# Depthwise-conv stage: tap weights held resident in bf16, a third gathered input buffer, and a new order of GLU and conv units

A Trainium2 kernel in raw Bass for eight cores, reviewed for correctness before it was run.

## The reference

~~~python
import jax, jax.numpy as jnp
from jax import lax
import numpy as np
D_MODEL = 2048
BATCH = 4
SEQ = 2048
DEPTH = 1
DEC_BATCH = 128
DEC_SEQ = 4
PAST_LEN = 16384
PAGE_SIZE = 128
CHUNK = 128
HEAD_DIM_A = 128
D_A = D_MODEL
H_A = D_A // HEAD_DIM_A
D_B = D_MODEL
K_CONV = 31
D_FF = 5632
EPS = 1e-6
SPLITS = (D_A, 2 * D_A, 2 * D_A + D_B, 2 * D_A + 2 * D_B, 2 * D_A + 2 * D_B + D_MODEL)
D_IN = 2 * D_A + 2 * D_B + 2 * D_MODEL
kernel_name = "hybrid_gmlp_conformer_conv_decode_step"
def rms_norm(x, g):
    xf = x.astype(jnp.float32)
    y = xf * lax.rsqrt(jnp.mean(xf * xf, axis=-1, keepdims=True) + EPS)
    return (y * g.astype(jnp.float32)).astype(x.dtype)
def layer_norm(x, g, b):
    xf = x.astype(jnp.float32)
    mu = jnp.mean(xf, axis=-1, keepdims=True)
    var = jnp.mean(jnp.square(xf - mu), axis=-1, keepdims=True)
    y = (xf - mu) * lax.rsqrt(var + EPS)
    return (y * g.astype(jnp.float32) + b.astype(jnp.float32)).astype(x.dtype)
def swiglu_ffn(x, w_gu, w_down):
    gate, up = jnp.split(x @ w_gu, 2, axis=-1)
    return (jax.nn.silu(gate) * up) @ w_down
def chunk_spatial_gating(u, v, w_s, b_s):
    n, t, _ = v.shape
    n_chunks = -(-t // CHUNK)
    pad = n_chunks * CHUNK - t
    vp = jnp.pad(v, ((0, 0), (0, pad), (0, 0)))
    vc = vp.reshape(n, n_chunks, CHUNK, H_A, HEAD_DIM_A)
    mask = jnp.tril(jnp.ones((CHUNK, CHUNK), dtype=w_s.dtype))
    w = w_s * mask[None]
    s = jnp.einsum('hij,ncjhd->ncihd', w, vc) + b_s.T[None, None, :, :, None]
    s = s.reshape(n, n_chunks * CHUNK, D_A)[:, :t]
    return u * s
def token_mixer(h, conv_prev, w_in, w_s, b_s, ln_v_g, ln_v_b, w_pa,
                w_dw, b_dw, ln_c_g, ln_c_b, w_pb, w_out):
    t = h.shape[1]
    p = h @ w_in
    ua, va, glu_a, glu_b, gate_a, gate_b = jnp.split(p, SPLITS, axis=-1)
    u = jax.nn.gelu(ua)
    v = layer_norm(jax.nn.gelu(va), ln_v_g, ln_v_b)
    y_a = chunk_spatial_gating(u, v, w_s, b_s) @ w_pa
    last_len = t - CHUNK * ((t - 1) // CHUNK)
    v_state = v[:, t - last_len:]
    g = glu_a * jax.nn.sigmoid(glu_b)
    gpad = jnp.concatenate([conv_prev.astype(g.dtype), g], axis=1)
    c = lax.conv_general_dilated(gpad, w_dw[:, None, :].astype(g.dtype), (1,), 'VALID',
                                 dimension_numbers=('NWC', 'WIO', 'NWC'),
                                 feature_group_count=D_B) + b_dw
    c = jax.nn.silu(layer_norm(c, ln_c_g, ln_c_b))
    y_b = c @ w_pb
    conv_state = gpad[:, -(K_CONV - 1):]
    m = jax.nn.sigmoid(gate_a) * y_a + jax.nn.sigmoid(gate_b) * y_b
    return m @ w_out, v_state, conv_state
def decoder_layer(x, conv_prev, ffn1_norm, ffn1_w_gu, ffn1_w_down, mix_norm, w_in, w_s, b_s,
                  ln_v_g, ln_v_b, w_pa, w_dw, b_dw, ln_c_g, ln_c_b, w_pb, w_out,
                  ffn2_norm, ffn2_w_gu, ffn2_w_down):
    x = x + 0.5 * swiglu_ffn(rms_norm(x, ffn1_norm), ffn1_w_gu, ffn1_w_down)
    mix, v_state, conv_state = token_mixer(rms_norm(x, mix_norm), conv_prev, w_in, w_s, b_s,
                                           ln_v_g, ln_v_b, w_pa, w_dw, b_dw, ln_c_g, ln_c_b,
                                           w_pb, w_out)
    x = x + mix
    x = x + 0.5 * swiglu_ffn(rms_norm(x, ffn2_norm), ffn2_w_gu, ffn2_w_down)
    return x, v_state, conv_state
def setup_inputs(seed: int = 0) -> dict:
    key = jax.random.key(seed)
    ks = jax.random.split(key, 24)
    f32 = jnp.float32
    def nrm(k, shape, scale):
        return jax.random.normal(k, shape, f32) * scale
    def gain(k, shape):
        return 1.0 + 0.02 * jax.random.normal(k, shape, f32)
    L = DEPTH
    return {
        "x_prompt": nrm(ks[0], (BATCH, SEQ, D_MODEL), 1.0),
        "x_sample": nrm(ks[1], (DEC_BATCH, DEC_SEQ, D_MODEL), 1.0),
        "cache_conv": nrm(ks[2], (L, DEC_BATCH, K_CONV - 1, D_B), 0.5),
        "ffn1_norm": gain(ks[3], (L, D_MODEL)),
        "ffn1_w_gu": nrm(ks[4], (L, D_MODEL, 2 * D_FF), D_MODEL ** -0.5),
        "ffn1_w_down": nrm(ks[5], (L, D_FF, D_MODEL), D_FF ** -0.5),
        "mix_norm": gain(ks[6], (L, D_MODEL)),
        "w_in": nrm(ks[7], (L, D_MODEL, D_IN), D_MODEL ** -0.5),
        "w_s": nrm(ks[8], (L, H_A, CHUNK, CHUNK), CHUNK ** -0.5),
        "b_s": gain(ks[9], (L, H_A, CHUNK)),
        "ln_v_g": gain(ks[10], (L, D_A)),
        "ln_v_b": nrm(ks[11], (L, D_A), 0.02),
        "w_pa": nrm(ks[12], (L, D_A, D_MODEL), D_A ** -0.5),
        "w_dw": nrm(ks[13], (L, K_CONV, D_B), K_CONV ** -0.5),
        "b_dw": nrm(ks[14], (L, D_B), 0.02),
        "ln_c_g": gain(ks[15], (L, D_B)),
        "ln_c_b": nrm(ks[16], (L, D_B), 0.02),
        "w_pb": nrm(ks[17], (L, D_B, D_MODEL), D_B ** -0.5),
        "w_out": nrm(ks[18], (L, D_MODEL, D_MODEL), D_MODEL ** -0.5),
        "ffn2_norm": gain(ks[19], (L, D_MODEL)),
        "ffn2_w_gu": nrm(ks[20], (L, D_MODEL, 2 * D_FF), D_MODEL ** -0.5),
        "ffn2_w_down": nrm(ks[21], (L, D_FF, D_MODEL), D_FF ** -0.5),
        "final_norm": gain(ks[22], (D_MODEL,)),
    }
def reference(x_prompt, x_sample, cache_conv, ffn1_norm, ffn1_w_gu, ffn1_w_down, mix_norm,
              w_in, w_s, b_s, ln_v_g, ln_v_b, w_pa, w_dw, b_dw, ln_c_g, ln_c_b, w_pb, w_out,
              ffn2_norm, ffn2_w_gu, ffn2_w_down, final_norm):
    xp, xs = x_prompt, x_sample
    vp_list, vs_list, cp_list, cs_list = [], [], [], []
    for l in range(DEPTH):
        params = (ffn1_norm[l], ffn1_w_gu[l], ffn1_w_down[l], mix_norm[l], w_in[l], w_s[l], b_s[l],
                  ln_v_g[l], ln_v_b[l], w_pa[l], w_dw[l], b_dw[l], ln_c_g[l], ln_c_b[l], w_pb[l],
                  w_out[l], ffn2_norm[l], ffn2_w_gu[l], ffn2_w_down[l])
        zero_conv = jnp.zeros((xp.shape[0], K_CONV - 1, D_B), dtype=xp.dtype)
        xp, v_p, c_p = decoder_layer(xp, zero_conv, *params)
        xs, v_s, c_s = decoder_layer(xs, cache_conv[l], *params)
        vp_list.append(v_p)
        vs_list.append(v_s)
        cp_list.append(c_p)
        cs_list.append(c_s)
    y_prompt = rms_norm(xp, final_norm)
    y_sample = rms_norm(xs, final_norm)
    chunk_v_prompt = jnp.stack(vp_list)
    chunk_v_sample = jnp.stack(vs_list)
    conv_state_prompt = jnp.stack(cp_list)
    conv_state_sample = jnp.stack(cs_list)
    return (y_prompt, y_sample, chunk_v_prompt, chunk_v_sample, conv_state_prompt, conv_state_sample)
~~~

## The kernel before

This version passed the check below.

Parts that the change does not touch are left out, as marked.

~~~python
import numpy as np
import concourse.bass as bass
import concourse.mybir as mybir
from concourse.bass_utils import run_bass_kernel_spmd
F32 = mybir.dt.float32
BF16 = mybir.dt.bfloat16
AF = mybir.ActivationFunctionType
ALU = mybir.AluOpType
D = 2048
KC = 16
DFF = 5632
NT = 1118
NB = 1088
EPS = 1e-6
ENGS = ["pe", "act", "dve", "pool", "sp"]
SEG_A = [(0, 364), (364, 364), (728, 390)]
SEG_B = [(0, 364), (364, 364), (728, 360)]
XOFF = [0, 23296, 46592]
PV_F1, PV_MIX, PV_F2, PV_FIN, PV_LCG, PV_LCB, PV_LVG, PV_LVB = range(8)
PV_BDW = 8 * 16
NPV = 8 * 16 + 64
NSLOT = 4
SLOT_B = 8192
SKEW = 3
OFF_PV = 0
OFF_ONES = OFF_PV + NPV * 4
OFF_EPS = OFF_ONES + 256
OFF_WST = OFF_EPS + 16
OFF_MS = OFF_WST + 4096
OFF_MSKC = OFF_MS + 2048
OFF_VST = OFF_MSKC + 128
OFF_MV = OFF_VST + 1728
OFF_RS = OFF_MV + 80
OFF_NM = OFF_RS + 48
OFF_SLOTS = 9280
assert OFF_NM + 48 <= OFF_SLOTS
OFF_A = OFF_SLOTS + NSLOT * SLOT_B
OFF_V = OFF_A
OFF_US = OFF_A + 36864
OFF_B = OFF_A + 71680
OFF_T = OFF_B + 71552
T_BYTES = 27520
ARENA_B = OFF_T + T_BYTES
class Plan:
    def __init__(self):
        self.q = {e: [] for e in ENGS}
        self.n = {e: 0 for e in ENGS}
        self.waited = {e: {} for e in ENGS}
        self.dcnt = {}
        self.needed = {e: set() for e in ENGS}
    def wait(self, eng, ev):
        if ev is None:
            return
        k, v = ev
        if self.waited[eng].get(k, 0) >= v:
            return
# ... lines 57 to 60 left out
    def op(self, eng, fn, deps=()):
# ... lines 62 to 65 left out
        return (eng, self.n[eng])
    def dma(self, eng, out, in_, semkey, deps=()):
        for d in deps:
            self.wait(eng, d)
        c = self.dcnt.get(semkey, 0) + 16
        self.dcnt[semkey] = c
        self.q[eng].append(("dma", out, in_, semkey))
        return (semkey, c)
    def last(self, eng):
        return (eng, self.n[eng]) if self.n[eng] > 0 else None
class Ring:
    def __init__(self, items):
        self.items = items
# ... lines 79 to 86 left out
def build_program():
    nc = bass.Bass("TRN2", target_bir_lowering=False)
    def din(name, shape):
        return nc.dram_tensor(name, shape, F32, kind="ExternalInput").ap()
    def dout(name, shape):
        return nc.dram_tensor(name, shape, F32, kind="ExternalOutput").ap()
    xin = [din("xin%d" % s, [128, KC, SEG_A[s][1]]) for s in range(3)]
    cache = din("cache", [16, 30, D])
    cachep = din("cachep", [128, KC, 4, 128])
    pv_d = din("pv", [128, NPV])
    mskc_d = din("mskc", [128, 32])
    wp_d = din("wp", [128, KC, 144])
    maskt_d = din("maskt", [128, 128])
    masks_d = din("masks", [94, 64])
    wst_d = din("wst", [128, 16, 128])
    wcol_d = din("wcol", [94, 16, 4])
    bsr_d = din("bsr", [1, D])
    lnvg_d = din("lnvg", [1, D])
# ... lines 105 to 117 left out
    vsamp_o = dout("vsamp", [64, D])
    cst_o = dout("cst", [128, KC, 94])
    csso_o = dout("csso", [16, 26, D])
    xsp = [nc.dram_tensor("xsp%d" % s, [128, KC, SEG_A[s][1]], F32, kind="Internal").ap() for s in range(3)]
    gd = nc.dram_tensor("gd", [KC, 128, 4, 280], BF16, kind="Internal").ap()
    cd = nc.dram_tensor("cd", [KC, 128, 4, 272], BF16, kind="Internal").ap()
    P = Plan()
    with nc.sbuf_tensor("arena", [128, ARENA_B // 4], F32) as arena, \
            nc.psum_tensor("ps", [128, 8, 512], F32) as ps:
        def view(off, shape, dt=F32):
            esz = 4 if dt == F32 else 2
            n = int(np.prod(shape))
            a = arena[:, off // 4:(off + n * esz) // 4]
            if dt != F32:
                a = a.bitcast(dt)
            if len(shape) == 2:
                a = a.rearrange("p (a b) -> p a b", a=shape[0])
            elif len(shape) == 3:
                a = a.rearrange("p (a b c) -> p a b c", a=shape[0], b=shape[1])
            return a
        PV = view(OFF_PV, [NPV])
        ONES = view(OFF_ONES, [128], BF16)
        EPSV = view(OFF_EPS, [4])
        WST = view(OFF_WST, [16, 128], BF16)
        MS = view(OFF_MS, [16, 64], BF16)
        MSKC = view(OFF_MSKC, [32])
        VST = view(OFF_VST, [9, 48])
        MV = view(OFF_MV, [9, 2])
        RS = view(OFF_RS, [9])
        NM = view(OFF_NM, [9])
        slots = [view(OFF_SLOTS + i * SLOT_B, [4096], BF16) for i in range(NSLOT)]
        X1 = [view(OFF_A + XOFF[s], [KC, SEG_A[s][1]]) for s in range(3)]
        X2 = [view(OFF_B + XOFF[s], [KC, SEG_B[s][1]]) for s in range(3)]
        H = view(OFF_B, [KC, NT], BF16)
        HID1 = view(OFF_B + 35776, [11, NT], BF16)
        CN = view(OFF_B + 35776, [KC, NB], BF16)
        H2 = view(OFF_US, [KC, NB], BF16)
        HID2 = view(OFF_A, [11, NB], BF16)
        V = view(OFF_V, [9, D], BF16)
        MM_ = view(OFF_V, [KC, NB], BF16)
        US = view(OFF_US, [KC, NB], BF16)
        RSTD = view(OFF_T, [1120])
        SQR = Ring([view(OFF_T + 4480 + i * 784, [392], BF16) for i in range(4)])
        TMPS = Ring([view(OFF_T + 7616 + i * 1568, [392]) for i in range(3)])
        banks = Ring([ps[:, b, :] for b in range(6)])
        stat_banks = Ring([ps[:, b, :] for b in (6, 7)])
        wring = Ring(slots)
        def mm(out, lhsT, rhs, start, stop, deps=()):
            return P.op("pe", lambda e: e.matmul(out, lhsT, rhs, start=start, stop=stop), deps)
        def act(out, in_, func, deps=(), **kw):
# ... lines 168 to 180 left out
        def pvc(g, k):
            return PV[:, g * 16 + k:g * 16 + k + 1]
        def wload(src, n, after=()):
            idx, slot, free = wring.get()
            ev = P.dma("pool", slot[:, 0:n], src, "w%d" % idx, deps=free + list(after))
            return idx, slot, ev
        def wk(slot):
            return slot[:, 0:4096].rearrange("p (k n) -> p k n", n=256)
# ... lines 189 to 192 left out
        def load_tokens(s):
            for g in range(4):
                x_ev[(s, g)] = P.dma("sp", X1[s][:, 4 * g:4 * g + 4, :], xin[s][:, 4 * g:4 * g + 4, :],
                                     "x%d_%d" % (s, g))
        load_tokens(0)
        ev_pv = P.dma("sp", PV, pv_d, "c_pv")
        load_tokens(1)
        load_tokens(2)
        def rms_steps(gidx, Xs, Hout, segs, s, xdep, out):
# ... lines 202 to 207 left out
            def step(k):
                def run():
                    if k == 0:
                        bi, bk, bfree = stat_banks.get()
                        st["bank"] = (bi, bk)
                        for q in range(3):
                            square(q)
                    else:
                        bfree = []
                    if k + 3 < KC:
# ... lines 218 to 224 left out
            def finish():
# ... lines 226 to 230 left out
                for k in range(KC):
                    o = Hout[:, k, x0:x0 + n] if Hout is not None else Xs[s][:, k, 0:n]
                    out[(s, k)] = stt(o, Xs[s][:, k, 0:n], pvc(gidx, k), RSTD[:, x0:x0 + n], ALU.mult, ALU.mult,
                                      deps=[er, ev_pv])
# ... lines 235 to 238 left out
        def ffn(w_gu, w_dn, segs, Hv, HID, Xs, hready, seg_steps, tail_steps, dn_seg, x_final, hook):
            hid = {}
            hid_free = {0: None, 1: None, 2: None}
            def unit(slot, lev, jj, s, steps):
                x0, n = segs[s]
                W = wk(slot)
# ... lines 245 to 247 left out
                for k in range(KC):
                    lg = mm(bg[:, 0:n], W[:, k, 0:128], Hv[:, k, x0:x0 + n], k == 0, k == KC - 1,
                            deps=[lev, hready[(s, k)]] + (gfree if k == 0 else []))
                ti, tmp, tfree = TMPS.get()
                ea = act(tmp[:, 0:n], bg[:, 0:n], AF.Silu, deps=[lg] + tfree)
                banks.release(gi_, [ea])
                run_steps(steps, 3)
                for k in range(KC):
                    lu = mm(bu[:, 0:n], W[:, k, 128:256], Hv[:, k, x0:x0 + n], k == 0, k == KC - 1,
                            deps=(ufree if k == 0 else []))
                ed = tt(HID[:, jj, x0:x0 + n], tmp[:, 0:n], bu[:, 0:n], ALU.mult, deps=[ea, lu, hid_free[s]])
                banks.release(ui_, [ed])
# ... lines 260 to 263 left out
            def down(W, m, mi, s, lev):
# ... lines 265 to 267 left out
                for jj in range(11):
                    ld = mm(bk[:, 0:n], W[:, jj, mi * 128:(mi + 1) * 128], HID[:, jj, x0:x0 + n], jj == 0, jj == 10,
                            deps=[lev, hid[s]] + (bfree if jj == 0 else []))
                ed = stt(Xs[s][:, m, 0:n], bk[:, 0:n], 0.5, Xs[s][:, m, 0:n], ALU.mult, ALU.add, deps=[ld])
                banks.release(bi, [ed])
                hid_free[s] = ld
                return ld, ed
            for gi in range(4):
                if gi == 0:
# ... lines 277 to 279 left out
                    for s in range(3):
                        for jj in range(SKEW):
                            wi, slot, lev = held[jj]
                            lu = unit(slot, lev, jj, s, seg_steps.get(s + 1, []) if s < 2 else [])
                            if s == 2:
                                wring.release(wi, [lu])
                        if s < 2:
                            run_steps(seg_steps.get(s + 1, []), 99)
                for jj in range(SKEW if gi == 0 else 0, 11):
                    wi, slot, lev = wload(w_gu[gi * 11 + jj], 4096)
                    lu = None
                    for s in range(3):
                        lu = unit(slot, lev, jj, s, [])
                    wring.release(wi, [lu])
                nm = 8 if gi < 3 else 8 - dn_seg
                for mp in range(nm):
                    wi, slot, lev = wload(w_dn[gi * 8 + mp], 2816)
                    W = slot[:, 0:2816].rearrange("p (j n) -> p j n", n=256)
                    ld = None
                    for mi in range(2):
                        for s in range(3):
                            ld, ed = down(W, mp * 2 + mi, mi, s, lev)
                            if gi == 3:
                                x_final[(s, mp * 2 + mi)] = ed
                    wring.release(wi, [ld])
                hook("g", gi)
                if gi == 3:
# ... lines 307 to 309 left out
                    for s in range(3):
                        for (mp, wi, slot, lev) in held:
                            W = slot[:, 0:2816].rearrange("p (j n) -> p j n", n=256)
# ... lines 313 to 317 left out
                            if s == 2:
                                wring.release(wi, [ld])
                        if s > 0:
                            run_steps(tail_steps[s - 1], 99)
                        hook("s", s)
        h1 = {}
        steps1 = {s: rms_steps(PV_F1, X1, H, SEG_A, s, lambda s_, k: x_ev[(s_, k // 4)], h1) for s in range(3)}
        x1f = {}
        hm = {}
        stepsm = {s: rms_steps(PV_MIX, X1, H, SEG_A, s, lambda s_, k: x1f[(s_, k)], hm) for s in range(3)}
        sp_ev = {}
        DN_SEG = 3
        cst = {}
        def hook1(what, i):
            if what == "w":
                return [] if i == 0 else [x_ev[(i - 1, 3)]]
            if what == "g" and i == 0:
                o = OFF_T + 12320
                WSTT = view(o, [16, 128])
                MT = view(o + 8192, [128])
                MSK = view(o + 8704, [64])
                WCOL = view(o + 8960, [16, 4])
                g_ev = P.last("pe")
                c_ev = None
                for dst, src in ((MSKC, mskc_d), (MT, maskt_d), (MSK[0:94], masks_d), (WCOL[0:94], wcol_d),
                                 (WSTT, wst_d)):
                    c_ev = P.dma("sp", dst, src, "c1", deps=[g_ev])
                cst["ev"] = c_ev
                cst["v"] = (WSTT, MT, MSK, WCOL)
                P.dma("sp", csso_o, cache[:, 4:30, :], "o_csso")
            if what == "g" and i == 1:
                WSTT, MT, MSK, WCOL = cst["v"]
                tt(WST, WSTT, MT.unsqueeze(1).to_broadcast([128, 16, 128]), ALU.mult, deps=[cst["ev"]])
                cst["done"] = tt(MS[0:94].rearrange("p h (i s) -> p h i s", s=16),
                                 WCOL[0:94].unsqueeze(3).to_broadcast([94, 16, 4, 16]),
                                 MSK[0:94].rearrange("p (i s) -> p i s", s=16).unsqueeze(1)
                                 .to_broadcast([94, 16, 4, 16]), ALU.mult)
            if what == "g" and i == 3:
                m1 = 16 - 2 * DN_SEG
                for s in range(3):
                    sp_ev[(s, 0)] = P.dma("sp", xsp[s][:, 0:m1, :], X1[s][:, 0:m1, :], "xsa%d" % s,
                                          deps=[x1f[(s, m1 - 1)]])
            if what == "s":
                m1 = 16 - 2 * DN_SEG
                sp_ev[(i, 1)] = P.dma("sp", xsp[i][:, m1:16, :], X1[i][:, m1:16, :], "xsb%d" % i,
                                      deps=[x1f[(i, 15)]])
            return []
        run_steps(steps1[0], 99)
        ffn(w_gu1, w_dn1, SEG_A, H, HID1, X1, h1, {1: steps1[1], 2: steps1[2]}, stepsm, DN_SEG, x1f, hook1)
        o = OFF_US
        WD = []
        for _i in range(2):
            WD.append(view(o, [4, 9, 128], BF16)); o += 9216
        CNPR = Ring([view(o + i * 2176, [4, 272], BF16) for i in range(2)]); o += 4352
        WPR = Ring([view(o + i * 576, [144]) for i in range(3)]); o += 1728
        GS = [view(o + i * 1024, [4, 8, 16], BF16) for i in range(3)]; o += 3072
        GPB = [view(o + i * 2240, [4, 280], BF16) for i in range(2)]; o += 4480
        assert o <= OFF_US + 34816
        TSR = Ring([view(OFF_T + 7616 + i * 1568, [392]) for i in range(3)])
        GP = [view(OFF_T + 12320 + i * 2240, [4, 280], BF16) for i in range(3)]
        GTF = [view(OFF_T + 19040 + i * 376, [94]) for i in range(2)]
        e_gpz = None
        for i in range(3):
            e_gpz = memset(GP[i][:, 0:2, 0:1], 0.0, deps=[cst["done"]])
        gp_free = [[], [], []]
        gtf_free = [[], []]
        gpb_free = [[], []]
        gs_free = [[], [], []]
        wd_free = [[], []]
        gl = {}
        sh = {}
        x1_dead = []
        def glu_unit(c, slot, lev, s, steps):
            x0, n = SEG_A[s]
            W = wk(slot)
            bbi, bb, bbfree = banks.get()
            ai, ba, afree = banks.get()
            lb = la = None
            for k in range(KC):
                lb = mm(bb[:, 0:n], W[:, k, 128:256], H[:, k, x0:x0 + n], k == 0, k == KC - 1,
                        deps=[lev, hm[(s, k)]] + (bbfree if k == 0 else []))
            ti, tsg, tfree = TSR.get()
            ea = act(tsg[:, 0:n], bb[:, 0:n], AF.Sigmoid, deps=[lb] + tfree)
            banks.release(bbi, [ea])
            run_steps(steps, 3)
            for k in range(KC):
                la = mm(ba[:, 0:n], W[:, k, 0:128], H[:, k, x0:x0 + n], k == 0, k == KC - 1,
                        deps=(afree if k == 0 else []))
            G = GP[c % 3]
            np_ = n if s < 2 else 296
            q0 = 8 + x0 // 4
            eg = tt(G[:, :, q0:q0 + np_ // 4].rearrange("p r q -> p q r"),
                    tsg[:, 0:np_].rearrange("p (q r) -> p q r", r=4),
                    ba[:, 0:np_].rearrange("p (q r) -> p q r", r=4), ALU.mult, deps=[ea, la] + gp_free[c % 3])
            if s == 2:
                tt(G[:, :, 264:280], tsg[:, 296:360].rearrange("p (r s) -> p r s", s=16),
                   ba[:, 296:360].rearrange("p (r s) -> p r s", s=16), ALU.mult)
                tt(G[:, 2:4, 0:1], tsg[:, 360:362].rearrange("p (r s) -> p r s", s=1),
                   ba[:, 360:362].rearrange("p (r s) -> p r s", s=1), ALU.mult)
                tt(G[:, :, 1:8].rearrange("p r q -> p q r"), tsg[:, 362:390].rearrange("p (q r) -> p q r", r=4),
                   ba[:, 362:390].rearrange("p (q r) -> p q r", r=4), ALU.mult)
                eg = tt(GTF[c % 2], tsg[:, 266:360], ba[:, 266:360], ALU.mult, deps=gtf_free[c % 2])
                gl[c] = eg
            banks.release(ai, [eg])
            TSR.release(ti, [eg])
            run_steps(steps, 3)
            return la
        def glu_out(c):
            ev = P.dma("sp", gd[c], GP[c % 3], "gw%d" % (c % 3), deps=[gl[c]])
            gp_free[c % 3] = [ev]
            od = P.dma("sp", cst_o[:, c, :], GTF[c % 2], "o_cst%d" % (c % 2))
            gtf_free[c % 2] = [od]
            r = None
            for j in range(4):
                r = P.dma("sp", GPB[c % 2][32 * j:32 * j + 32], gd[c].rearrange("(g c) j n -> j c g n", g=4)[j],
                          "gr%d" % (c % 2), deps=[ev] + gpb_free[c % 2] + x1_dead)
            sh[c] = r
        def conv_weights(c):
            wi, wp, wfree = WPR.get()
            wev = P.dma("sp", wp, wp_d[:, c, :], "wp%d" % wi, deps=wfree + x1_dead)
            e = None
            for h in range(2):
                e = tt(WD[c % 2][:, 2 * h:2 * h + 2].rearrange("p g b (i c) -> p (g b i) c", c=32),
                       MSKC.unsqueeze(1).to_broadcast([128, 72, 32]),
                       wp[:, 72 * h:72 * h + 72].unsqueeze(2).to_broadcast([128, 72, 32]), ALU.mult,
                       deps=[wev] + wd_free[c % 2] + x1_dead)
            WPR.release(wi, [e])
            gsev = P.dma("pool", GS[c % 3], cachep[:, c].rearrange("p g (q s) -> p g q s", s=16), "gs%d" % (c % 3),
                         deps=gs_free[c % 3] + x1_dead)
            return e, gsev
        cw = {}
        cn_ev = {}
        def conv(c):
            e_w, e_gs = cw[c]
            ci, cnp, cfree = CNPR.get()
            ev = ls = None
            Wd, G, S = WD[c % 2], GPB[c % 2], GS[c % 3]
            for g in range(4):
                bi, bk, bfree = banks.get()
                for b in range(9):
                    mm(bk[:, 0:256], Wd[:, g, b, :], G[:, g, b:b + 256], b == 0, b == 8,
                       deps=[e_w, sh[c]] + (bfree if b == 0 else []))
                for b in range(9):
                    rhs = S[:, g, b, :] if b < 8 else G[:, g, 264:280]
                    ls = mm(bk[:, 256:272], Wd[:, g, b, :], rhs, b == 0, b == 8, deps=[e_gs])
                ev = act(cnp[:, g, :], bk[:, 0:272], AF.Identity, deps=[ls] + cfree,
                         bias=PV[:, PV_BDW + 4 * c + g:PV_BDW + 4 * c + g + 1], scale=1.0)
                banks.release(bi, [ev])
            wd_free[c % 2] = [ls]
            gpb_free[c % 2] = [ls]
            gs_free[c % 3] = [ls]
            wv = P.dma("sp", cd[c], cnp, "cw%d" % ci, deps=[ev])
            CNPR.release(ci, [wv])
            r = None
            for g in range(4):
                r = P.dma("sp", CN[32 * g:32 * g + 32, c].rearrange("p (i n) -> p i n", n=272),
                          cd[c].rearrange("(i c) g n -> g c i n", i=4)[g], "cr%d" % (c % 4), deps=[wv])
            cn_ev[c] = r
        held = [wload(w_glu[c], 4096) for c in range(SKEW)]
        for s in range(3):
            for c in range(SKEW):
                wi, slot, lev = held[c]
                la = glu_unit(c, slot, lev, s, stepsm[2])
                if s == 2:
                    wring.release(wi, [la])
                    if c == 0:
                        x1_dead = [hm[(0, 15)], hm[(1, 15)], hm[(2, 15)]] + list(sp_ev.values())
                    cw[c] = conv_weights(c) if c < 2 else None
                    if c < 2:
                        glu_out(c)
            if s == 0:
                run_steps(stepsm[2], 99)
        conv(0)
        cw[2] = conv_weights(2)
        glu_out(2)
        conv(1)
        for c in range(SKEW, KC):
            wi, slot, lev = wload(w_glu[c], 4096)
            cw[c] = conv_weights(c)
            la = None
            for s in range(3):
                la = glu_unit(c, slot, lev, s, [])
            wring.release(wi, [la])
            glu_out(c)
            conv(c - 1)
        conv(KC - 1)
        MEAN = view(OFF_T, [NB])
        RSC = view(OFF_T + 4352, [NB])
        SQC = Ring([view(OFF_T + 8704 + i * 768, [384], BF16) for i in range(6)])
        TBR = Ring([view(OFF_T + 8704, [NB]), view(OFF_T + 13056, [NB])])
        BSB = view(OFF_T + 19328, [D])
        bs_ev = P.dma("sp", BSB, bsr_d.to_broadcast([128, D]), "bs", deps=gp_free[0] + gp_free[1] + gp_free[2]
                      + gtf_free[0] + gtf_free[1])
        def rowsum(q):
            def run():
                rbi, rbk, rbfree = banks.get()
                erw = mm(rbk[:, 0:512], ONES, WST[:, 4 * q:4 * q + 4, :].rearrange("p a b -> p (a b)"), True, True,
                         deps=rbfree + [cst["done"]])
                for hh in range(4):
                    h = 4 * q + hh
                    e = stt(BSB[:, h * 128:(h + 1) * 128], rbk[:, hh * 128:(hh + 1) * 128], pvc(PV_LVB, h),
                            BSB[:, h * 128:(h + 1) * 128], ALU.mult, ALU.add, deps=[erw, bs_ev])
                banks.release(rbi, [e])
            return run
        cn_all = [cn_ev[c] for c in range(KC)]
        t_dead = [gl[KC - 1], hm[(2, 15)]]
        lnst = {}
        def ln_square(s, k):
            x0, n = SEG_B[s]
            si, sq, sfree = SQC.get()
            ea = act(sq[:, 0:n], CN[:, k, x0:x0 + n], AF.Square, deps=cn_all + t_dead + sfree)
            lnst[(s, k)] = (si, sq, ea)
        def ln_step(s, k):
            def run():
                x0, n = SEG_B[s]
                f1 = f2 = []
                if k == 0:
# ... lines 535 to 581 left out
        vt = [(t, 128, t * 128) for t in range(8)] + [(8, 94, 1024)]
        v_wait = x1_dead
        st_ev = {}
        for nb in range(8):
            wi, slot, lev = wload(w_v[nb], 4096)
            W = wk(slot)
            lm = None
            for (t, rows, hc) in vt:
                bi, bk, bfree = banks.get()
                for k in range(KC):
                    lm = mm(bk[0:rows, 0:256], H[:, k, hc:hc + rows], W[:, k, :], k == 0, k == KC - 1,
                            deps=[lev] + (bfree if k == 0 else []))
                eg = act(V[0:rows, t, nb * 256:(nb + 1) * 256], bk[0:rows, 0:256], AF.Gelu_apprx_tanh,
                         deps=[lm] + v_wait)
# ... lines 596 to 598 left out
                if nb >= 1:
                    if side:
                        run_steps(side, 2)
                    elif t % 2 == 0:
                        run_steps(side_b, 1)
            wring.release(wi, [lm])
        run_steps(side, 99)
        run_steps(side_b, 99)
# ... lines 607 to 613 left out
        LNG = view(OFF_US + 4 * 2176, [D])
        LNB = view(OFF_US + 4 * 2176 + 8192, [D])
        VT = view(OFF_US + 4 * 2176 + 16384, [D])
        conv_dead = [cn_ev[KC - 1], wd_free[0][0], wd_free[1][0]]
        P.dma("sp", LNG, lnvg_d.to_broadcast([128, D]), "ln", deps=conv_dead)
        ln_ev = P.dma("sp", LNB, lnvb_d.to_broadcast([128, D]), "ln", deps=conv_dead)
        v_ev = {}
        for t in range(8):
            if t == 7:
                e_vt = act(VT, V[:, 7, :], AF.Identity, deps=[e_nm] + conv_dead, scale=RS[:, 7:8], bias=NM[:, 7:8])
            v_ev[t] = ts(V[:, t, :], V[:, t, :], RS[:, t:t + 1], NM[:, t:t + 1], ALU.mult, ALU.add,
                         deps=[e_nm] + ([e_vt] if t == 7 else []))
        def v_out(rows, out, e_in, key):
            e1 = tt(VT[0:rows], VT[0:rows], LNG[0:rows], ALU.mult, deps=[e_in, ln_ev])
            e2 = tt(VT[0:rows], VT[0:rows], LNB[0:rows], ALU.add, deps=[e1])
            return P.dma("sp", out, VT[0:rows], key, deps=[e2])
        U32 = [view(OFF_T + i * 4352, [NB]) for i in range(2)]
        T1R = Ring([view(OFF_T + 8704 + i * 2048, [512]) for i in range(2)])
        ln_done = [cn_fin[k] for k in range(KC)]
        u_free = [[lnst["e5"]] + ln_done, [lnst["e5"]] + ln_done]
# ... lines 634 to 637 left out
        def u_unit(c, W, ci, s, lev):
# ... lines 639 to 641 left out
            for k in range(KC):
                lm = mm(bk[:, 0:n], W[:, k, ci * 128:(ci + 1) * 128], H[:, k, x0:x0 + n], k == 0, k == KC - 1,
                        deps=[lev] + (bfree if k == 0 else []))
            u_ev[c] = act(U32[c % 2][:, x0:x0 + n], bk[:, 0:n], AF.Gelu_apprx_tanh, deps=[lm] + u_free[c % 2])
            banks.release(bi, [u_ev[c]])
            return lm
        def spatial(c):
            u = U32[c % 2]
            e_us = None
            for hf in range(2):
                bi, bk, bfree = banks.get()
                lg = None
                for t in range(4):
                    lg = mm(bk[:, t * 128:(t + 1) * 128], V[:, 4 * hf + t, c * 128:(c + 1) * 128], WST[:, c, :],
                            True, True, deps=[v_ev[4 * hf + t]] + (bfree if t == 0 else []))
                ti, t1, tfree = T1R.get()
                e1 = stt(t1.rearrange("p (t i) -> p t i", i=128), bk.rearrange("p (t i) -> p t i", i=128),
# ... lines 659 to 679 left out
        for cp_ in range(8):
            wi, slot, lev = wload(w_u[cp_], 4096)
            W = wk(slot)
            lm = None
            for ci in range(2):
# ... lines 685 to 689 left out
                if c >= 1:
                    spatial(c - 1)
            wring.release(wi, [lm])
        spatial(KC - 1)
        SAR = Ring([view(OFF_T + i * 1472, [364]) for i in range(2)])
        SBR = Ring([view(OFF_T + 2944 + i * 1472, [364]) for i in range(2)])
        TAR = Ring([(view(OFF_T + 5888 + i * 2944, [364]), view(OFF_T + 7360 + i * 2944, [364])) for i in range(2)])
# ... lines 697 to 699 left out
        for c in range(KC):
# ... lines 701 to 704 left out
            for s in range(3):
# ... lines 706 to 709 left out
                for k in range(KC):
                    lga = mm(bga[:, 0:n], W2[:, k, 0:128], H[:, k, x0:x0 + n], k == 0, k == KC - 1,
                             deps=[lev2] + (f3 if k == 0 else []))
                for k in range(KC):
                    lgb = mm(bgb[:, 0:n], W2[:, k, 128:256], H[:, k, x0:x0 + n], k == 0, k == KC - 1,
                             deps=(f4 if k == 0 else []))
                for k in range(KC):
                    lyb = mm(byb[:, 0:n], W1[:, k, 128:256], CN[:, k, x0:x0 + n], k == 0, k == KC - 1,
                             deps=[lev1, cn_fin[k]] + (f2 if k == 0 else []))
                for k in range(KC):
                    lya = mm(bya[:, 0:n], W1[:, k, 0:128], US[:, k, x0:x0 + n], k == 0, k == KC - 1,
                             deps=[us_all] + (f1 if k == 0 else []))
                sai, sa, saf = SAR.get()
                sbi, sb, sbf = SBR.get()
# ... lines 724 to 738 left out
        for mg in range(4):
            for s in range(3):
                rl[(s, mg)] = P.dma("sp", X2[s][:, 4 * mg:4 * mg + 4, :],
                                    xsp[s][:, 4 * mg:4 * mg + 4, 0:SEG_B[s][1]], "xr%d_%d" % (s, mg),
                                    deps=[lya, lyb, lgb, sp_ev[(s, 0)], sp_ev[(s, 1)]])
# ... lines 744 to 746 left out
        def out_unit(W, mi, m, s, lev):
# ... lines 748 to 750 left out
            for k in range(KC):
                lm = mm(bk[:, 0:n], W[:, k, mi * 128:(mi + 1) * 128], MM_[:, k, x0:x0 + n], k == 0, k == KC - 1,
                        deps=[lev, m_ev] + (bfree if k == 0 else []))
            x2f[(s, m)] = tt(X2[s][:, m, :], bk[:, 0:n], X2[s][:, m, :], ALU.add, deps=[lm, rl[(s, m // 4)]])
            banks.release(bi, [x2f[(s, m)]])
            return lm
        OUT_SEG = 3
        for mp in range(8 - OUT_SEG):
            wi, slot, lev = wload(w_out[mp], 4096)
            lm = None
            for mi in range(2):
                for s in range(3):
                    lm = out_unit(wk(slot), mi, mp * 2 + mi, s, lev)
            wring.release(wi, [lm])
        held = [(mp,) + wload(w_out[mp], 4096) for mp in range(8 - OUT_SEG, 8)]
        for s in range(3):
            for (mp, wi, slot, lev) in held:
                for mi in range(2):
                    lm = out_unit(wk(slot), mi, mp * 2 + mi, s, lev)
                    if s > 0:
                        run_steps(steps2[s - 1], 3)
                if s == 2:
                    wring.release(wi, [lm])
            if s > 0:
                run_steps(steps2[s - 1], 99)
        x3f = {}
        yf = {}
        stepsf = {s: rms_steps(PV_FIN, X2, None, SEG_B, s, lambda s_, k: x3f[(s_, k)], yf) for s in range(3)}
        def hook2(what, i):
            return []
        ffn(w_gu2, w_dn2, SEG_B, H2, HID2, X2, h2, {1: steps2[2]}, stepsf, 3, x3f, hook2)
        run_steps(stepsf[2], 99)
        for s in range(3):
            x0, n = SEG_B[s]
            for g in range(4):
                P.dma("sp", y_o[:, 4 * g:4 * g + 4, x0:x0 + n], X2[s][:, 4 * g:4 * g + 4, :], "o_y",
                      deps=[yf[(s, 4 * g + 3)]])
        for ok_ in sorted(k for k in P.dcnt if k.startswith("o_")):
            P.wait("sp", (ok_, P.dcnt[ok_]))
        dkeys = sorted(P.dcnt.keys())
        import contextlib
        with contextlib.ExitStack() as stack:
            esem = {e: stack.enter_context(nc.semaphore("s_" + e)) for e in ("pe", "act", "dve", "pool")}
            dsem = {k: stack.enter_context(nc.semaphore("d_" + k)) for k in dkeys}
            block = stack.enter_context(nc.Block())
            sigval = {}
            for e in ("pe", "act", "dve", "pool"):
                need = sorted(P.needed[e])
                sigval[e] = {idx: i + 1 for i, idx in enumerate(need)}
            def emit(eng, e):
                for item in P.q[eng]:
                    if item[0] == "wait":
                        k, v = item[1], item[2]
                        if k in esem:
                            e.wait_ge(esem[k], sigval[k][v])
                        else:
                            e.wait_ge(dsem[k], v)
                    elif item[0] == "op":
                        ins = item[1](e)
                        idx = item[2]
                        if eng in sigval and idx in sigval[eng]:
                            ins.then_inc(esem[eng], 1)
                    else:
                        ins = e.dma_start(out=item[1], in_=item[2])
                        ins.then_inc(dsem[item[3]], 16)
# ... lines 816 to 825 left out
            def _(e):
                emit("pool", e)
            @block.sync
            def _(e):
                emit("sp", e)
    return nc
_CACHE = {}
def _consts():
# ... lines 834 to 839 left out
    mskc = np.tile(np.eye(32, dtype=np.float32), (4, 1))
# ... lines 841 to 854 left out
def _pack_taps(wd):
    wp = np.zeros((4, 32, KC, 4, 9, 4), np.float32)
    w = wd.reshape(31, KC, 4, 32)
    for j in range(4):
        for b in range(9):
            for i in range(4):
                k = 4 * b + j - i - 2
                if 0 <= k <= 30:
                    wp[j, :, :, :, b, i] = w[k].transpose(2, 0, 1)
    return wp.reshape(128, KC, 144)
def _pack_cache(cc):
    out = np.zeros((4, 32, KC, 4, 8, 16), np.float32)
    c = cc.reshape(16, 30, KC, 4, 32)
    for j in range(4):
        for q in range(8):
# ... lines 870 to 873 left out
def kernel(x_prompt, x_sample, cache_conv, ffn1_norm, ffn1_w_gu, ffn1_w_down, mix_norm,
# ... lines 875 to 877 left out
    A = lambda a: np.ascontiguousarray(np.asarray(a, dtype=f32))
# ... lines 879 to 887 left out
    pv[:, PV_BDW:] = np.tile(A(b_dw[0]).reshape(64, 32).T, (4, 1))
# ... lines 889 to 893 left out
    shared = {
        "pv": pv, "mskc": mskc, "maskt": maskt, "masks": masks, "wst": wst, "wcol": wcol,
        "wp": _pack_taps(A(w_dw[0])),
        "bsr": A(b_s[0]).reshape(1, D), "lnvg": A(ln_v_g[0]).reshape(1, D), "lnvb": A(ln_v_b[0]).reshape(1, D),
        "w_gu1": _pack_cols([A(ffn1_w_gu[0])], [[(0, j * 128, 128), (0, DFF + j * 128, 128)] for j in range(44)]),
# ... lines 899 to 909 left out
    for c in range(8):
# ... lines 911 to 918 left out
        for s, (x0, n) in enumerate(SEG_A):
            m["xin%d" % s] = np.ascontiguousarray(xc[x0:x0 + n].reshape(n, KC, 128).transpose(2, 1, 0))
        cc = cache_conv[0, c * 16:(c + 1) * 16]
        m["cache"] = np.ascontiguousarray(cc)
        m["cachep"] = _pack_cache(cc)
        in_maps.append(m)
    res = run_bass_kernel_spmd(nc, in_maps, core_ids=list(range(8)))
    R = res.results
# ... lines 927 to 932 left out
    for c in range(8):
# ... lines 934 to 939 left out
        css[0, c * 16:(c + 1) * 16, 0:26] = r["csso"]
        g = r["cst"].transpose(2, 1, 0).reshape(94, D)
        css[0, c * 16:(c + 1) * 16, 26:30] = g[30:94].reshape(4, 16, D).transpose(1, 0, 2)
        if hf == 1:
# ... lines 944 to 947 left out
~~~

## The change

The change takes the small per-channel-block tap loads off the conv path. All taps and the diagonal mask are cast to bf16 and loaded once during the first FFN, so each block's banded weights are built on VectorE from resident data. The gathered GLU input gets three buffers instead of two. The first convs are deferred behind further GLU units, so TensorE does not wait for the DRAM round trip, and weight building and cache loads run ahead of the conv that needs them.

~~~diff
--- before.py
+++ after.py
@@ -27,9 +27,9 @@
 OFF_EPS = OFF_ONES + 256
 OFF_WST = OFF_EPS + 16
 OFF_MS = OFF_WST + 4096
 OFF_MSKC = OFF_MS + 2048
-OFF_VST = OFF_MSKC + 128
+OFF_VST = OFF_MSKC + 64
 OFF_MV = OFF_VST + 1728
 OFF_RS = OFF_MV + 80
 OFF_NM = OFF_RS + 48
 OFF_SLOTS = 9280
@@ -139,9 +139,10 @@
         ONES = view(OFF_ONES, [128], BF16)
         EPSV = view(OFF_EPS, [4])
         WST = view(OFF_WST, [16, 128], BF16)
         MS = view(OFF_MS, [16, 64], BF16)
-        MSKC = view(OFF_MSKC, [32])
+        MSKC = view(OFF_MSKC, [32], BF16)
+        WP = view(OFF_T + 19840, [KC, 144], BF16)
         VST = view(OFF_VST, [9, 48])
         MV = view(OFF_MV, [9, 2])
         RS = view(OFF_RS, [9])
         NM = view(OFF_NM, [9])
@@ -338,9 +339,9 @@
                 MSK = view(o + 8704, [64])
                 WCOL = view(o + 8960, [16, 4])
                 g_ev = P.last("pe")
                 c_ev = None
-                for dst, src in ((MSKC, mskc_d), (MT, maskt_d), (MSK[0:94], masks_d), (WCOL[0:94], wcol_d),
+                for dst, src in ((MT, maskt_d), (MSK[0:94], masks_d), (WCOL[0:94], wcol_d),
                                  (WSTT, wst_d)):
                     c_ev = P.dma("sp", dst, src, "c1", deps=[g_ev])
                 cst["ev"] = c_ev
                 cst["v"] = (WSTT, MT, MSK, WCOL)
@@ -351,8 +352,11 @@
                 cst["done"] = tt(MS[0:94].rearrange("p h (i s) -> p h i s", s=16),
                                  WCOL[0:94].unsqueeze(3).to_broadcast([94, 16, 4, 16]),
                                  MSK[0:94].rearrange("p (i s) -> p i s", s=16).unsqueeze(1)
                                  .to_broadcast([94, 16, 4, 16]), ALU.mult)
+            if what == "g" and i == 2:
+                P.dma("pool", MSKC, mskc_d, "c_wp", deps=[cst["done"]])
+                cst["wp"] = P.dma("pool", WP, wp_d, "c_wp")
             if what == "g" and i == 3:
                 m1 = 16 - 2 * DN_SEG
                 for s in range(3):
                     sp_ev[(s, 0)] = P.dma("sp", xsp[s][:, 0:m1, :], X1[s][:, 0:m1, :], "xsa%d" % s,
@@ -368,11 +372,10 @@
         WD = []
         for _i in range(2):
             WD.append(view(o, [4, 9, 128], BF16)); o += 9216
         CNPR = Ring([view(o + i * 2176, [4, 272], BF16) for i in range(2)]); o += 4352
-        WPR = Ring([view(o + i * 576, [144]) for i in range(3)]); o += 1728
         GS = [view(o + i * 1024, [4, 8, 16], BF16) for i in range(3)]; o += 3072
-        GPB = [view(o + i * 2240, [4, 280], BF16) for i in range(2)]; o += 4480
+        GPB = [view(o + i * 2240, [4, 280], BF16) for i in range(3)]; o += 6720
         assert o <= OFF_US + 34816
         TSR = Ring([view(OFF_T + 7616 + i * 1568, [392]) for i in range(3)])
         GP = [view(OFF_T + 12320 + i * 2240, [4, 280], BF16) for i in range(3)]
         GTF = [view(OFF_T + 19040 + i * 376, [94]) for i in range(2)]
@@ -380,9 +383,9 @@
         for i in range(3):
             e_gpz = memset(GP[i][:, 0:2, 0:1], 0.0, deps=[cst["done"]])
         gp_free = [[], [], []]
         gtf_free = [[], []]
-        gpb_free = [[], []]
+        gpb_free = [[], [], []]
         gs_free = [[], [], []]
         wd_free = [[], []]
         gl = {}
         sh = {}
@@ -428,31 +431,31 @@
             od = P.dma("sp", cst_o[:, c, :], GTF[c % 2], "o_cst%d" % (c % 2))
             gtf_free[c % 2] = [od]
             r = None
             for j in range(4):
-                r = P.dma("sp", GPB[c % 2][32 * j:32 * j + 32], gd[c].rearrange("(g c) j n -> j c g n", g=4)[j],
-                          "gr%d" % (c % 2), deps=[ev] + gpb_free[c % 2] + x1_dead)
+                r = P.dma("sp", GPB[c % 3][32 * j:32 * j + 32], gd[c].rearrange("(g c) j n -> j c g n", g=4)[j],
+                          "gr%d" % (c % 3), deps=[ev] + gpb_free[c % 3] + x1_dead)
             sh[c] = r
         def conv_weights(c):
-            wi, wp, wfree = WPR.get()
-            wev = P.dma("sp", wp, wp_d[:, c, :], "wp%d" % wi, deps=wfree + x1_dead)
+            wp = WP[:, c]
             e = None
             for h in range(2):
                 e = tt(WD[c % 2][:, 2 * h:2 * h + 2].rearrange("p g b (i c) -> p (g b i) c", c=32),
                        MSKC.unsqueeze(1).to_broadcast([128, 72, 32]),
                        wp[:, 72 * h:72 * h + 72].unsqueeze(2).to_broadcast([128, 72, 32]), ALU.mult,
-                       deps=[wev] + wd_free[c % 2] + x1_dead)
-            WPR.release(wi, [e])
-            gsev = P.dma("pool", GS[c % 3], cachep[:, c].rearrange("p g (q s) -> p g q s", s=16), "gs%d" % (c % 3),
+                       deps=[cst["wp"]] + wd_free[c % 2] + x1_dead)
+            return e
+        def conv_cache(c):
+            return P.dma("pool", GS[c % 3], cachep[:, c].rearrange("p g (q s) -> p g q s", s=16), "gs%d" % (c % 3),
                          deps=gs_free[c % 3] + x1_dead)
-            return e, gsev
+        cg = {}
         cw = {}
         cn_ev = {}
         def conv(c):
-            e_w, e_gs = cw[c]
+            e_w, e_gs = cw[c], cg[c]
             ci, cnp, cfree = CNPR.get()
             ev = ls = None
-            Wd, G, S = WD[c % 2], GPB[c % 2], GS[c % 3]
+            Wd, G, S = WD[c % 2], GPB[c % 3], GS[c % 3]
             for g in range(4):
                 bi, bk, bfree = banks.get()
                 for b in range(9):
                     mm(bk[:, 0:256], Wd[:, g, b, :], G[:, g, b:b + 256], b == 0, b == 8,
@@ -463,9 +466,9 @@
                 ev = act(cnp[:, g, :], bk[:, 0:272], AF.Identity, deps=[ls] + cfree,
                          bias=PV[:, PV_BDW + 4 * c + g:PV_BDW + 4 * c + g + 1], scale=1.0)
                 banks.release(bi, [ev])
             wd_free[c % 2] = [ls]
-            gpb_free[c % 2] = [ls]
+            gpb_free[c % 3] = [ls]
             gs_free[c % 3] = [ls]
             wv = P.dma("sp", cd[c], cnp, "cw%d" % ci, deps=[ev])
             CNPR.release(ci, [wv])
             r = None
@@ -481,34 +484,37 @@
                 if s == 2:
                     wring.release(wi, [la])
                     if c == 0:
                         x1_dead = [hm[(0, 15)], hm[(1, 15)], hm[(2, 15)]] + list(sp_ev.values())
-                    cw[c] = conv_weights(c) if c < 2 else None
-                    if c < 2:
-                        glu_out(c)
+                    glu_out(c)
             if s == 0:
                 run_steps(stepsm[2], 99)
-        conv(0)
-        cw[2] = conv_weights(2)
-        glu_out(2)
-        conv(1)
+        for c in range(3):
+            cg[c] = conv_cache(c)
+        cw[0] = conv_weights(0)
+        cw[1] = conv_weights(1)
+        order = {3: [0], 4: [1, 2], 5: [3, 4]}
         for c in range(SKEW, KC):
             wi, slot, lev = wload(w_glu[c], 4096)
-            cw[c] = conv_weights(c)
             la = None
             for s in range(3):
                 la = glu_unit(c, slot, lev, s, [])
             wring.release(wi, [la])
             glu_out(c)
-            conv(c - 1)
+            for cc in order.get(c, [c - 1]):
+                conv(cc)
+                if cc + 2 < KC:
+                    cw[cc + 2] = conv_weights(cc + 2)
+                if cc + 3 < KC:
+                    cg[cc + 3] = conv_cache(cc + 3)
         conv(KC - 1)
         MEAN = view(OFF_T, [NB])
         RSC = view(OFF_T + 4352, [NB])
         SQC = Ring([view(OFF_T + 8704 + i * 768, [384], BF16) for i in range(6)])
         TBR = Ring([view(OFF_T + 8704, [NB]), view(OFF_T + 13056, [NB])])
         BSB = view(OFF_T + 19328, [D])
         bs_ev = P.dma("sp", BSB, bsr_d.to_broadcast([128, D]), "bs", deps=gp_free[0] + gp_free[1] + gp_free[2]
-                      + gtf_free[0] + gtf_free[1])
+                      + gtf_free[0] + gtf_free[1] + [cw[KC - 1]])
         def rowsum(q):
             def run():
                 rbi, rbk, rbfree = banks.get()
                 erw = mm(rbk[:, 0:512], ONES, WST[:, 4 * q:4 * q + 4, :].rearrange("p a b -> p (a b)"), True, True,
~~~

## The check

The check is the build for the chip, then a run in the instruction-level simulator with its race detector on. The run must end, and the outputs must be finite and agree with the reference within bounds. The ways it can end:

A. it passes
B. a data race: two accesses to the same memory (SBUF, PSUM or DRAM) that nothing orders, a PSUM bank conflict among them
C. a semaphore race: a wait that different increments can meet, or an increment or clear that is not ordered with a wait and can change what the wait sees
D. deadlock or hang: instructions wait on each other for ever, whether the build finds the cycle, the simulator stops, or the run times out
E. NaN or inf turns up in an output or on the way
F. wrong values: finite, but they differ from the reference by more than the check allows
G. a read of memory that was never written or still holds another tile's data, or an access out of bounds
H. the build refuses the kernel: no space, an operand or instruction that the hardware rules do not allow, or a check of the builder such as low-precision accumulation
I. the chip stops the program with an error

## The review, before the run

**Order of the conv stage (least trusted).** The prologue now calls `glu_out(c)` for c = 0, 1, 2, which fills all three `GPB` buffers before any conv is planned. The main loop then runs, for c = 3: `glu_unit(3)` three times, `glu_out(3)`, and only then `conv(0)` from `order = {3: [0], 4: [1, 2], 5: [3, 4]}`.

`glu_out(3)` writes `GPB[c % 3]`, which is `GPB[0]`. Its dependencies are `[ev] + gpb_free[c % 3] + x1_dead`. `gpb_free[0]` is still `[]`, because only `conv(0)` sets it with `gpb_free[c % 3] = [ls]`, and that call comes later in the plan. Dependencies are read when the call is made, so no wait on `conv(0)` is emitted.

The remaining dependencies do not order the two either:
- `ev` is the `gw0` write of `gd[3]`. It follows `gl[3]` on VectorE, which follows the last GLU matmul of block 3.
- On PE, `conv(0)` comes after that matmul.
- `x1_dead` concerns only the norm steps and the spill DMAs.

`conv(0)` waits for `sh[0]` = ("gr0", 64), which says block 0 arrived. It does not hold back the block 3 DMAs, so PE reads of `GPB[0]` and sync-queue writes of `GPB[0]` are unordered.

Rough times put them close together. `conv(0)` is four groups of nine 256-column and nine 16-column matmuls, about 5 us warm. The block 3 gather starts after a few VectorE ops and a DRAM write of about 2 us or more. Values may even come out right in a given run, but the hazard remains.

The fault recurs once: `glu_out(4)` writes `GPB[1]` before `conv(1)` at c = 4. At c = 5, `glu_out(5)` writes `GPB[2]` after `conv(2)` and is safe. From c = 6 on, `gpb_free` holds conv(c-3). Three buffers are one too few for this lag, or the conv must be planned before `glu_out(c)`.

The block 0 and block 3 gathers also both write `GPB[0]` with no wait on `gr0` between them, but SP first waits for block 3's `gw0`, a later write of the same queue on the same 16 engines. The Trainium skill's "DMA: Bandwidth & Descriptors" says that sharing a queue does not order DMA writes, but that an SDMA engine's semaphore increment lands only after every earlier write from that engine.

**Semaphore counts.** `gr0` receives 64 per block, and block 3's increments are not held behind conv(0)'s wait at 64. The old kernel already had such a pattern on `cr%d`: four blocks per key, all waited on only at the end. It passed, so a semaphore report looks less likely than a memory report. `c_wp` reaches 32 from two DMAs and is waited at 32. `c1` now totals 64 and is waited at 64.

**Resident taps.** `WP` covers T bytes 19840 to 24448. It overlaps the old WSTT tail, MT, MSK and WCOL. The MSKC DMA waits for `cst["done"]`, and the WP DMA follows that wait on the pool sequencer. `GTF` ends at 19792, so there is no overlap. `BSB` (19328 to 27520) overlaps WP, but its load now waits for `cw[KC - 1]`, the last reader. Safe.

**Other space.** MSKC is 64 bytes in bf16, and the tables end at 9152, below 9280. The US-area buffers end at 32576, within 34816. Safe.

**WD and GS reuse.** `conv_weights(cc + 2)` and `conv_cache(cc + 3)` are planned after `conv(cc)`, so `wd_free` and `gs_free` are set in time. Every index 0 to 15 is produced before use. Safe.

**GP reuse.** `glu_unit(3)` waits for `gp_free[0]`, the `gd[0]` write. Safe.

**Deadlock.** Pool waits for conv(cc) before later weight loads. conv(cc) needs only weights loaded earlier. No cycle.

**Build and numerics.** The casting DMAs are on the pool queue, which that skill page requires. The mask is exact in bf16, and the product was already stored in bf16. Rounding the taps first gives the same product, since the mask is 0 or 1.

Chances: A 3, B 84, C 6, D 1, E 1, F 3, G 1, H 1, I 0.
Forecast: B

## The result

The version failed with a data race.

~~~text
RaceCondition: Single-core race (core 0)
WRITE(arena) without proper synchronization with prior op READ(arena) which is PE instruction #6817, but this WRITE is only synchronized with PE instructions through #6816. The current op is SDMA packets on HWDGE queue of SP (qSPDynamicHW) engines 0,1,2,3,4,5,6,7,8,9,10,11,12,13,14,15 (#44 on engine 0).
Prior Instruction I-7582 :  PE Matmult out=[dt.float32@ps_set:[[4096, 128], [1, 256]]] in=[dt.bfloat16@arena_set+52384:[[106400, 128], [1, 256]], dt.bfloat16@arena_set+39456:[[106400, 128], [1, 128]]] start_tensor_calc=True stop_tensor_calc=False tile_size=(128, 128) tile_position=(0, 0) 
Current Instruction I-29392 :  SP DMACopy out=[dt.bfloat16@arena_set+52384:[[106400, 32], [280, 4], [1, 280]]] in=[dt.bfloat16@gd_set+430080:[[1120, 32], [35840, 4], [1, 280]]] queue=qSPDynamicHW mode=Copy oob_is_err=True cce_op=AluOpType.bypass single_packet=False ant_dge_precooked=True  update:S[d_gr0]+=16
~~~

## The repair

A later version passed the same check. Against the failing version:

~~~diff
--- before.py
+++ after.py
@@ -383,18 +383,20 @@
         for i in range(3):
             e_gpz = memset(GP[i][:, 0:2, 0:1], 0.0, deps=[cst["done"]])
         gp_free = [[], [], []]
         gtf_free = [[], []]
         gpb_free = [[], [], []]
         gs_free = [[], [], []]
         wd_free = [[], []]
         gl = {}
         sh = {}
+        gw = {}
+        cn_ev = {}
         x1_dead = []
         def glu_unit(c, slot, lev, s, steps):
             x0, n = SEG_A[s]
             W = wk(slot)
             bbi, bb, bbfree = banks.get()
             ai, ba, afree = banks.get()
             lb = la = None
             for k in range(KC):
                 lb = mm(bb[:, 0:n], W[:, k, 128:256], H[:, k, x0:x0 + n], k == 0, k == KC - 1,
@@ -424,38 +426,42 @@
             banks.release(ai, [eg])
             TSR.release(ti, [eg])
             run_steps(steps, 3)
             return la
         def glu_out(c):
             ev = P.dma("sp", gd[c], GP[c % 3], "gw%d" % (c % 3), deps=[gl[c]])
             gp_free[c % 3] = [ev]
             od = P.dma("sp", cst_o[:, c, :], GTF[c % 2], "o_cst%d" % (c % 2))
             gtf_free[c % 2] = [od]
+            gw[c] = ev
+        def glu_in():
+            c = len(sh)
+            if c not in gw or (c >= 3 and c - 3 not in cn_ev):
+                return
             r = None
             for j in range(4):
                 r = P.dma("sp", GPB[c % 3][32 * j:32 * j + 32], gd[c].rearrange("(g c) j n -> j c g n", g=4)[j],
-                          "gr%d" % (c % 3), deps=[ev] + gpb_free[c % 3] + x1_dead)
+                          "gr%d" % (c % 3), deps=[gw[c]] + gpb_free[c % 3] + x1_dead)
             sh[c] = r
         def conv_weights(c):
             wp = WP[:, c]
             e = None
             for h in range(2):
                 e = tt(WD[c % 2][:, 2 * h:2 * h + 2].rearrange("p g b (i c) -> p (g b i) c", c=32),
                        MSKC.unsqueeze(1).to_broadcast([128, 72, 32]),
                        wp[:, 72 * h:72 * h + 72].unsqueeze(2).to_broadcast([128, 72, 32]), ALU.mult,
                        deps=[cst["wp"]] + wd_free[c % 2] + x1_dead)
             return e
         def conv_cache(c):
             return P.dma("pool", GS[c % 3], cachep[:, c].rearrange("p g (q s) -> p g q s", s=16), "gs%d" % (c % 3),
                          deps=gs_free[c % 3] + x1_dead)
         cg = {}
         cw = {}
-        cn_ev = {}
         def conv(c):
             e_w, e_gs = cw[c], cg[c]
             ci, cnp, cfree = CNPR.get()
             ev = ls = None
             Wd, G, S = WD[c % 2], GPB[c % 3], GS[c % 3]
             for g in range(4):
                 bi, bk, bfree = banks.get()
                 for b in range(9):
                     mm(bk[:, 0:256], Wd[:, g, b, :], G[:, g, b:b + 256], b == 0, b == 8,
@@ -480,34 +486,37 @@
         for s in range(3):
             for c in range(SKEW):
                 wi, slot, lev = held[c]
                 la = glu_unit(c, slot, lev, s, stepsm[2])
                 if s == 2:
                     wring.release(wi, [la])
                     if c == 0:
                         x1_dead = [hm[(0, 15)], hm[(1, 15)], hm[(2, 15)]] + list(sp_ev.values())
                     glu_out(c)
+                    glu_in()
             if s == 0:
                 run_steps(stepsm[2], 99)
         for c in range(3):
             cg[c] = conv_cache(c)
         cw[0] = conv_weights(0)
         cw[1] = conv_weights(1)
         order = {3: [0], 4: [1, 2], 5: [3, 4]}
         for c in range(SKEW, KC):
             wi, slot, lev = wload(w_glu[c], 4096)
             la = None
             for s in range(3):
                 la = glu_unit(c, slot, lev, s, [])
             wring.release(wi, [la])
             glu_out(c)
+            glu_in()
             for cc in order.get(c, [c - 1]):
                 conv(cc)
+                glu_in()
                 if cc + 2 < KC:
                     cw[cc + 2] = conv_weights(cc + 2)
                 if cc + 3 < KC:
                     cg[cc + 3] = conv_cache(cc + 3)
         conv(KC - 1)
         MEAN = view(OFF_T, [NB])
         RSC = view(OFF_T + 4352, [NB])
         SQC = Ring([view(OFF_T + 8704 + i * 768, [384], BF16) for i in range(6)])
         TBR = Ring([view(OFF_T + 8704, [NB]), view(OFF_T + 13056, [NB])])
~~~

## Which parts matter

Each of these was run through the same check:

- only the part of the repair at lines 392 to 392 (from `x1_dead = []`) of the failing version: failed with a data race, as before
- the repair without its part at lines 452 to 452 (from `cn_ev = {}`) of the failing version: passed the check
- the repair without its part at lines 489 to 489 (from `if s == 0:`) of the failing version: passed the check

## Why

**The fault.** A gathered input buffer is refilled while the only wait that would protect it does not exist yet. `glu_out(c)` gathers into `GPB[c % 3]` with `deps=[ev] + gpb_free[c % 3] + x1_dead`. The list is read when the call is made. `gpb_free[0]` starts as `[]` and is first set by `gpb_free[c % 3] = [ls]` inside `conv(0)`.

The new order fills all three buffers in the prologue. The main loop then calls `glu_out(c)` before `for cc in order.get(c, [c - 1]):`, and `order` gives `3: [0]`. So `glu_out(3)` is planned before `conv(0)`, and its wait on block 0's reader is absent. The earlier kernel had two buffers, but each `glu_out(c)` from c = 2 on came after `conv(c - 2)`, so its list was filled wherever a buffer was reused.

**How the message comes about.**
- `OFF_US` is 78912 bytes. Adding 18432 (WD), 4352 (CNPR) and 3072 (GS) gives 104768 bytes, or bf16 element 52384. This is `GPB[0]`.
- The matmul's other operand, 39456, is `OFF_US / 2`, the start of `WD[0]`.
- The DMA source offset 430080 is 3 × 143360, and one block of `gd` holds 128 × 4 × 280 = 143360 elements. The current op is therefore block 3's gather, part j = 0.
- `WD[0]` and `GPB[0]` meet in convs 0, 6 and 12. Only `conv(0)` can precede block 3's gather without a wait. The operand offsets are those of its first matmul, g = 0, b = 0.
- PE numbers agree. FFN1 has 44 × 3 × 32 = 4224 unit matmuls and 4 × 16 × 3 × 11 = 2112 down matmuls. Four GLU blocks add 384. The norm steps add 96 if each step, whose body is partly left out, issues one. The sum is 6816.

The gather waits for block 3's `gw0`, which follows `gl[3]`, which follows the last GLU matmul of block 3, #6816. Nothing carries it on to #6817, the first matmul of `conv(0)`.

By the code, the same happens between `glu_out(4)` and `conv(1)` on `GPB[1]`. The printed message does not show it.

**The repair.** It moves the gather out of `glu_out` into `glu_in()`. That function returns while `c >= 3 and c - 3 not in cn_ev`. `conv` sets `cn_ev[c]` after `gpb_free[c % 3]`, so the list now holds `conv(c - 3)`'s last matmul when the gather reads it. The call after `conv(cc)` then plans block 3's gather behind `conv(0)`.

This is a cure, because the DMA gets a real wait on PE. It also puts `conv(0)`, which itself waits for `sh[0]`, between block 0's and block 3's gathers into `GPB[0]`.

**What the runs of parts decide.**
- The new empty dictionaries `gw` and `cn_ev` alone leave the race.
- Deleting the later `cn_ev = {}` is not needed. No conv has run by then, so rebinding an empty dictionary loses nothing.
- The prologue's `glu_in()` is not needed for correctness. Without it, the calls in the main loop catch up: gather 0 before `conv(0)`, gather 1 after it, gathers 2, 3 and 4 around `conv(1)` and `conv(2)`.

The split, the guard and the calls in the main loop remain as the active parts. They were not tested one by one, and leaving out both unneeded parts together was not run. The evidence does not settle whether the failing version's values would have been wrong.

## On a chip

The fault could do harm on a chip: the refill of `GPB[0]` may land while `conv(0)` is still reading it, so some of its matmuls would use block 3's data and give finite wrong values, depending on timing. This rests on the code and on the Trainium skill's "Trainium Architecture — The Big Picture", which says engines synchronise only through semaphores and calls unsynchronised concurrent access a real hazard; no chip run is shown.

## The review in hindsight

The review was right. The deciding step was asking what the dependency list held at the moment of the call: "`gpb_free[0]` is still `[]`, because only `conv(0)` sets it with `gpb_free[c % 3] = [ls]`, and that call comes later in the plan." It then followed the other dependencies and found that they reach PE only as far as the last GLU matmul of block 3. The tool's #6816 against #6817 shows that boundary.

It named the buffer, the block, the two engines and the second occurrence on `GPB[1]`. Of its two suggested remedies, "the conv must be planned before `glu_out(c)`" is close to the repair, which delays only the gather and keeps the `gd` write early.

Its second hazard, the two gathers into `GPB[0]`, was not what the tool reported, so that point stays unconfirmed by the run. Its reading of the space, WP overlap and WD/GS reuse questions as safe agrees with the passing repair, which leaves all of those lines alone. On semaphores it only called a report less likely; the repair also puts block 3's `gr0` increments behind `conv(0)`'s wait.

## What to carry to other kernels

Where a planner copies a "free" list into an instruction's waits at call time, an empty list means no wait at all, not a wait for a later reader. When a change reorders producers and consumers or alters the buffer count, list the calls in planning order and check that the reader of item c − N is planned before the writer of item c, for N buffers. Do this for the prologue and the first trips in particular: here the trips from c = 5 on were ordered, and c = 3 and c = 4 were not.
